# A change to a kernel

A Trainium2 kernel in raw Bass. Each change is traced through the code before it is run; then its result is given, and at the end why.

## The inputs

From the reference program:

~~~python
D_MODEL = 2048
BATCH = 1
SEQ = 256
DEPTH = 2
CTX_LEN = 256
GRID_W = 64
N_EVEN = (DEPTH + 1) // 2
N_ODD = DEPTH // 2
ADA_CHUNKS = 6
NORM_EPS = 1e-6
A_WIDTH = D_MODEL // 2
A_HEAD_DIM = 64
A_HEADS = A_WIDTH // (2 * A_HEAD_DIM)
ROPE_BASE = 10000.0
Q_BLOCK = 128
B_WIDTH = D_MODEL - A_WIDTH
B_HEAD_DIM = 64
B_HEADS = B_WIDTH // B_HEAD_DIM
DECAY_LORA = 64
ICLR_LORA = 64
GATE_LORA = 160
GN_EPS = 64e-5
B_COLS = 3 * B_WIDTH + 2 * DECAY_LORA + 2 * ICLR_LORA + GATE_LORA
IN_COLS = 3 * A_WIDTH + B_COLS
CONV_WIDTH = 31
CONV_CH = D_MODEL
D_FF = 4 * D_MODEL
kernel_name = 'hybrid_diffattn_rwkv7_conformer_dit'
~~~

The reference program's inputs, by name, type and shape:

~~~text
x: float32 [1, 256, 2048]
c: float32 [1, 2048]
ctx: float32 [1, 256, 2048]
c_ctx: float32 [2048]
ada_w: float32 [2, 2048, 12288]
ada_b: float32 [2, 12288]
norm1_g: float32 [2, 2048]
norm2_g: float32 [2, 2048]
mlp_w1: float32 [2, 2048, 8192]
mlp_w2: float32 [2, 8192, 2048]
mix_in_w: float32 [1, 2048, 6560]
mix_out_w: float32 [1, 2048, 2048]
q_norm_g: float32 [1, 64]
k_norm_g: float32 [1, 64]
lambda_q1: float32 [1, 64]
lambda_k1: float32 [1, 64]
lambda_q2: float32 [1, 64]
lambda_k2: float32 [1, 64]
subln_g: float32 [1, 128]
shift_mu: float32 [1, 3488]
decay_w0: float32 [1, 2, 1024]
decay_up: float32 [1, 2, 64, 1024]
iclr_a0: float32 [1, 2, 1024]
iclr_up: float32 [1, 2, 64, 1024]
gate_up: float32 [1, 160, 1024]
k_k: float32 [1, 1024]
k_a: float32 [1, 1024]
r_k: float32 [1, 16, 64]
gn_w: float32 [1, 1024]
gn_b: float32 [1, 1024]
conv_pw1_w: float32 [1, 2048, 4096]
conv_pw1_b: float32 [1, 4096]
conv_dw_w: float32 [1, 31, 2048]
conv_dw_b: float32 [1, 2048]
conv_ln_g: float32 [1, 2048]
conv_ln_b: float32 [1, 2048]
conv_pw2_w: float32 [1, 2048, 2048]
conv_pw2_b: float32 [1, 2048]
~~~

## The kernel

This version passes the check below. Parts that the changes do not touch are left out, as marked.

~~~python
from contextlib import ExitStack
import itertools
import numpy as np
import concourse.bass as bass
from concourse import mybir
ALU = mybir.AluOpType
ACT = mybir.ActivationFunctionType
F32 = mybir.dt.float32
F32R = mybir.dt.float32r
AX_X = mybir.AxisListType.X
P = 128
D = 2048
KT = D // P
SEQ = 256
TOK = 512
# ... lines 16 to 20 left out
HEADS = 8
HD = 64
# ... lines 23 to 29 left out
PADW = TAPS // 2
# ... lines 31 to 35 left out
HB = P // 2
# ... lines 37 to 77 left out
    def inc(self, ins):
        ins.then_inc(self.sem, 1)
        self.n += 1
# ... lines 81 to 103 left out
PE_F = 7
# ... lines 105 to 112 left out
SCAN = [[0, 1, 2, 3], [1, 0, 3, 2]]
NSTEP = 2 * len(SCAN[0])
RW_DVE = 36
class Pass:
    def __init__(self, reg, off):
        self.reg, self.off = reg, off
    def n(self, per, c=0):
        return self.reg * per + (self.off * per + c)
    def ds(self, n, first=0):
        return bass.ds(self.reg * n + (self.off * n + first), n)
    def next(self):
        return Pass(self.reg, self.off + 1)
    def last(self):
        return Pass(self.reg, self.off - 1)
# ... lines 127 to 134 left out
        sb("blk", P, P)
# ... lines 136 to 138 left out
        sb("bv", P, SEQ)
# ... lines 140 to 150 left out
        sb("t12", P, 2, TOK)
        sb("a", P, 2, TOK)
        sb("kd", P, 2, TOK)
        sb("lw", P, 2, 4, P)
        sb("ep", P, 2, 4, P + 1)
        sb("en", P, 2, 4, P + 1)
        sb("pm", P, 2, 4, 2)
# ... lines 158 to 197 left out
def build_trunk(nc, a, out):
    with ExitStack() as top:
        def sb(stack, name, shape, dt=F32):
            return stack.enter_context(nc.sbuf_tensor(name, shape, dt))
        def sem(name):
            return top.enter_context(nc.semaphore(name))
# ... lines 204 to 206 left out
        ps = top.enter_context(nc.psum_tensor("ps", [P, 8, NB], F32))
# ... lines 208 to 214 left out
        part = line[:, 2:4, :]
# ... lines 216 to 218 left out
        ident = sb(top, "ident_t", [P, P])
# ... lines 220 to 271 left out
        rw, at = rwkv_memory(nc)
        gn_std, gn_rate, mixed, gate_val = (tmpa[:, n // 2, n % 2 * SEQ:n % 2 * SEQ + SEQ] for n in range(4))
        bonus_val = [rw["bv"][:, :], line[:, 1, 0:SEQ]]
# ... lines 275 to 296 left out
        COLS = P0_ROWS + P1_ROWS + 2 * 96
# ... lines 298 to 319 left out
        def send(sp, src, n, before, between=None):
# ... lines 321 to 349 left out
        def act_ada(act, layer, col, q, slot, stored, acc):
            act.wait_ge(pe_ada, q * 4 + 4)
            act.wait_ge(ada_st, stored)
            nc.scalar.activation(part[:, slot, :], ps[:, ADA_ACC[acc], :], ACT.Copy).then_inc(ada_part, 1)
            act.wait_ge(ada_part, q + 1)
            act.dma_start(mod_d[layer, :, bass.ds(col, NB)], part[0:P:32, slot, :]).then_inc(ada_st, 16)
# ... lines 356 to 370 left out
        def pe_product(pe, m, groups, before_chunk=None, bank_free=None):
            for c in range(NCH):
# ... lines 373 to 376 left out
                for g, (stationary, wc, x_hi, x_lo, dst, opens) in enumerate(groups):
                    if c == 0 and bank_free:
                        bank_free(g)
                    for kk in range(CHUNK):
# ... lines 381 to 387 left out
                        for i, (l, r) in enumerate(seq):
                            mm = pe.matmul(dst, l, r, start=(first and i == 0 and opens), stop=(last and i == 2),
                                           skip_group_check=True)
# ... lines 391 to 409 left out
        def pe_joined(pe, m, base, before_chunk=None, bank_free=None):
            for c in range(NCH):
# ... lines 412 to 415 left out
                for j in range(4):
                    if c == 0 and j == 0:
                        bank_free()
                    for kk in range(CHUNK):
                        k = c * CHUNK + kk
                        both = xa[:, k, :, :].rearrange("p a t -> p (a t)")
                        pe.matmul(ps[:, base + j, :], split_hi[:, c, kk, j * P:(j + 1) * P], both, start=(k == 0), stop=False,
                                  skip_group_check=True)
# ... lines 424 to 449 left out
        def dve_first_columns(dve, steps, p):
            dve.wait_ge(col_ps, 2 * p + 2)
            for st in range(2):
                for o in (4 * p, 16 + 4 * p):
                    ins = nc.vector.tensor_tensor(mcol[:, 32 * st + o:32 * st + o + 4], ps[:, 6, COLS + 32 * st + o:COLS + 32 * st + o + 4],
# ... lines 455 to 457 left out
            ins.then_inc(cols_ok, 1)
# ... lines 459 to 467 left out
        def dve_first_modulate(dve, k0, k1):
            for k in range(k0, k1):
# ... lines 470 to 472 left out
                for n, sh in ((0, 32), (1, 0)):
                    ins = nc.vector.tensor_scalar(tmpa[:, k % 2, n * SEQ:(n + 1) * SEQ], xT[:, k, n * SEQ:(n + 1) * SEQ],
                                                  gcol[:, n, k:k + 1], mcol[:, sh + k:sh + k + 1], ALU.mult, ALU.add)
                ins.then_inc(tr_ts, 1)
# ... lines 477 to 507 left out
        def act_squares(act, steps, k, count, tiles=range(2)):
# ... lines 509 to 518 left out
        def dve_rdiag(dve, q, t, steps):
# ... lines 520 to 523 left out
            nc.vector.tensor_scalar(rdiag[:, t, :], ident[:, :], small[:, 8 + t:9 + t], None, ALU.mult).then_inc(norm_xn, 1)
        def dve_modulate(dve, n0, col, hi, lo, behind_first):
            g, sh = col
            for c in range(NCH):
                for n in (n0 + 2 * c, n0 + 2 * c + 1):
# ... lines 529 to 531 left out
                    for seg in range(2):
                        k = 2 * (n - n0) + seg
                        ins = nc.vector.tensor_scalar(tmpa[:, n % 2, seg * SEQ:(seg + 1) * SEQ], ps[:, n % 4, seg * SEQ:(seg + 1) * SEQ],
                                                      g[:, k:k + 1], sh[:, k:k + 1], ALU.mult, ALU.add)
                    ins.then_inc(tr_ts, 1)
# ... lines 537 to 548 left out
        def act_stats(act, q, x, xn, tiles):
            for t in range(tiles):
                ins = nc.scalar.activation(xn[:, t, :], x[:, t, :], ACT.Square, accum_out=small[:, t:t + 1])
            ins.then_inc(sig_done, 1)
# ... lines 553 to 555 left out
        def dve_scale(dve, q, steps, x, xn, tiles):
            dve.wait_ge(norm_std, q + 1)
            steps.link(nc.vector.reciprocal(small[:, 8:8 + tiles], small[:, 4:4 + tiles]))
            for t in range(tiles):
                ins = nc.vector.tensor_scalar(xn[:, t, :], x[:, t, :], small[:, 8 + t:9 + t], None, ALU.mult)
            ins.then_inc(norm_xn, 1)
# ... lines 562 to 574 left out
        def gate_bias(pool, l, c):
            pool.dma_start(gate[:, :], a["ada_b"][l:l + 1, c * D:(c + 1) * D].to_broadcast([P, D])).then_inc(gate_in, 16)
        def gate_part(pool, n, l, c, g):
# ... lines 578 to 580 left out
            pool.dma_start(gate[:, :], mod_d[l, g:g + 1, c * D:(c + 1) * D].to_broadcast([P, D]), accum_op=ALU.add).then_inc(gate_in, 16)
# ... lines 582 to 753 left out
        rws = {n: sem("rw_" + n) for n in (
            "cst", "cst2", "lora", "init", "in", "gin", "k", "sq", "nrm_ps", "nrm", "a_ps", "a", "z_ps", "lw",
            "cum_ps", "cum", "v", "prod", "tr_ps", "tr", "sc_ps", "sc", "mb", "mt_d", "mbt_ps", "mt_a", "z_lev", "zz", "tt", "th",
            "so_ps", "so", "gg_ps", "gg", "qx_ps", "o_ps", "o", "st_ps", "sp", "epi_ps", "om", "sqo", "pr",
            "g_ps", "y", "bv", "khd", "rs", "gc")}
# ... lines 759 to 761 left out
        NSC = 6
        EARLY_SC, LATE_SC = [3, 4], [[7, 5], [6, 3]]
# ... lines 764 to 778 stand in the diff
            return rw["scl"][:, :, j - 4, :, :] if j >= 4 else rw["scc"][:, :, j, :, :]
        def strict_scores(b):
            return rw["scl" if b else "scc"][:, :, :, 0, :]
        flat = lambda n: rw[n][:, :, :, :].rearrange("p d c s -> p (d c s)")
        lora_in = flat("ep").rearrange("p (j s t) -> p j s t", j=2, s=2)
        gate_rows = flat("en")[:, 0:2 * (SEQ + 2)].rearrange("p (s t) -> p s t", s=2)
        def rwkv_pool(pool, steps, first):
            R = rw["rkv"]
            def load_inputs(x):
                pool.wait_ge(rws["v"], x.n(1, 1))
                pool.wait_ge(rws["z_ps"], x.n(2, 2))
                pool.wait_ge(rws["a_ps"], x.n(2, 2))
                steps.inc_now()
                for j, r0 in ((1, AW), (2, 2 * AW)):
                    pool.dma_start(R[:, j, :, 1:SEQ + 1], rwkv_d[x.ds(P, r0), :].rearrange("p (s t) -> p s t", s=2)).then_inc(rws["in"], 16)
                pool.dma_start(R[:, 0, 1, 1:SEQ + 1], rwkv_d[x.ds(P), SEQ:TOK]).then_inc(rws["in"], 16)
                pool.dma_start(rw["wup"][0:HD, :, :], a["decay_up"][0].rearrange("d r n -> r d n")[:, :, x.ds(P)]).then_inc(rws["in"], 16)
                pool.dma_start(rw["aup"][:, :], a["iclr_up"][0].rearrange("d r n -> (d r) n")[:, x.ds(P)]).then_inc(rws["in"], 16)
                pool.dma_start(rw["wup"][HD:HD + 1, :, :], a["decay_w0"][:, :, x.ds(P)]).then_inc(rws["in"], 16)
# ... lines 798 to 805 left out
            W, G, T = rws, nc.gpsimd, rw["table"]
            pool.wait_ge(W["cst"], 64)
            t12, kd, o = rw["t12"], rw["kd"], rw["o"]
# ... lines 809 to 811 left out
            def normalised(x):
                pool.wait_ge(W["rs"], x.n(2, 2))
                steps.link(G.tensor_tensor(mixed, o[:, :], gn_rate, ALU.mult))
                steps.link(G.tensor_scalar(mixed, mixed, column(x, C_GW), column(x, C_GB), ALU.mult, ALU.add))
                pool.wait_ge(W["bv"], x.n(1, 1))
                steps.link(G.tensor_tensor(mixed, mixed, bonus_val[x.off % 2], ALU.add))
            def gated(x):
# ... lines 819 to 826 stand in the diff
                pool.wait_ge(W["pr"], x.n(1, 1))
            def shifted(x, n, src, tmp, dst):
                steps.link(G.tensor_tensor(tmp, src[..., 0:SEQ], src[..., 2:SEQ + 2], ALU.add))
                steps.link(G.tensor_scalar(tmp, tmp, column(x, C_HR + n), None, ALU.mult))
                steps.link(G.tensor_scalar(dst, src[..., 1:SEQ + 1], column(x, C_OR + n), None, ALU.mult))
                return G.tensor_tensor(dst, dst, tmp, ALU.add)
# ... lines 833 to 836 left out
                pool.wait_ge(W["k"], x.n(1, 1))
            stage_end(pool, 2)
# ... lines 839 to 853 stand in the diff
                        gate_part(pool, 0, 0, 2, g)
        def act_lora_loads(act):
            for j, r0 in enumerate((WL0, AL0)):
                act.dma_start(lora_in[:, j, :, 1:SEQ + 1], rwkv_d[r0:r0 + P, :].rearrange("p (s t) -> p s t", s=2)).then_inc(rws["lora"], 16)
            act.dma_start(gate_rows[:, 0, 1:SEQ + 1], rwkv_d[GL0:GL0 + P, SEQ:TOK]).then_inc(rws["lora"], 16)
            act.dma_start(gate_rows[0:32, 1, 1:SEQ + 1], rwkv_d[GL0 + P:GL0 + GATE, SEQ:TOK]).then_inc(rws["lora"], 16)
        def act_lora_squash(act):
            W = rws
            act.wait_ge(W["init"], 1)
            nc.scalar.activation(rw["th"][:, 0, :], rw["t12"][:, 0, :], ACT.Tanh).then_inc(W["cst2"], 1)
# ... lines 864 to 866 left out
            nc.scalar.activation(rw["sg"][:, 0, :], rw["t12"][:, 1, 0:SEQ], ACT.Sigmoid).then_inc(W["cst2"], 1)
            nc.scalar.activation(rw["sg"][0:32, 1, :], rw["t12"][0:32, 1, SEQ:TOK], ACT.Sigmoid).then_inc(W["cst2"], 1)
# ... lines 869 to 878 left out
        def rwkv_act(act, steps, attention):
            W, T = rws, rw["table"]
            four = lambda b: ps[:, b, :].rearrange("p (t s) -> p t s", t=4)
            def key_squares(x):
                act.wait_ge(W["k"], x.n(1, 1))
                nc.scalar.activation(rw["t12"][:, 0, :], rw["k"][:, :], ACT.Square, scale=T[:, x.off, C_KK:C_KK + 1]).then_inc(W["sq"], 1)
            def rates(x):
                for d in range(2):
                    act.wait_ge(W["a_ps"], x.n(2, d + 3))
                    nc.scalar.activation(rw["a"][:, d, :], ps[:, prep_bank(x, "a", d), :], ACT.Sigmoid,
                                         bias=T[:, x.off, C_A0 + d:C_A0 + d + 1]).then_inc(W["a"], 1)
            def decays(x, ds=range(2)):
                for d in ds:
                    act.wait_ge(W["z_ps"], x.n(2, d + 3))
                    nc.scalar.activation(rw["lw"][:, d, :, :], four(prep_bank(x, "z", d)), ACT.Sigmoid).then_inc(W["lw"], 1)
            def key_norm(x):
                act.wait_ge(W["nrm_ps"], x.n(1, 1))
                nc.scalar.activation(rw["t12"][:, 1, :], ps[:, prep_bank(x, "norm"), :], ACT.Sqrt).then_inc(W["nrm"], 1)
            def exponentials(x, ns):
# ... lines 898 to 903 stand in the diff
            def turned(x):
                for n, dst in enumerate([rw["vt"][:, :, :], rw["kht"][:, 0, :, :], rw["bht"][:, 0, :, :],
# ... lines 906 to 908 left out
            def deviation_squares(x):
                act.wait_ge(W["om"], x.n(1, 1))
# ... lines 911 to 916 stand in the diff
                nc.scalar.activation(gate_val, ps[:, EPI, 0:SEQ], ACT.Copy).then_inc(W["gc"], 1)
            def level_values(x, k):
# ... lines 919 to 923 left out
            def turned_keys(x, s):
                act.wait_ge(W["so_ps"], x.n(8, s + 1))
                nc.scalar.activation(rw["rx"][:, s:NSTEP:2, :, 1, :], ps[:, KEYB[s], :].rearrange("p (c h k) -> p c h k", h=2, k=HD),
                                     ACT.Copy).then_inc(W["so"], 1)
            def value_inputs(x, b):
                act.wait_ge(W["so_ps"], x.n(8, 3 + b))
                nc.scalar.activation(rw["rx"][:, 4 * b:4 * b + 4, :, 0, :], ps[:, VALB[b], :].rearrange("p (j h k) -> p j h k", h=2, k=HD),
                                     ACT.Copy).then_inc(W["so"], 1)
            def solutions(x, p):
                act.wait_ge(W["so_ps"], x.n(8, 5 + p))
# ... lines 934 to 940 stand in the diff
            def state(x, j):
                act.wait_ge(W["st_ps"], x.n(NST, j + 1))
                o = slice(j * HD, (j + 1) * HD)
# ... lines 944 to 994 stand in the diff
            def norm_and_exponentials():
                key_norm(p0)
                exponentials(p0, range(4))
            def first_rates():
                key_squares(p0)
                rates(p0)
            attention(first_rates, lambda: decays(p0), norm_and_exponentials)
# ... lines 1002 to 1033 left out
        def dve_lora(dve, steps, part):
# ... lines 1035 to 1042 left out
            if part == 0:
                dve.wait_ge(W["lora"], 64)
                shift(two(rw["t12"][:, 0, :]), lora_in[:, 0, :, :], two(kd0), cur[:, 0:1], cur[:, 4:5]).then_inc(W["init"], 1)
# ... lines 1046 to 1052 left out
            else:
                shift(rw["t12"][0:32, 1, SEQ:TOK], gate_rows[0:32, 1, :], kd0[0:32, 0:SEQ], cur[0:32, 3:4], cur[0:32, 7:8]).then_inc(W["init"], 1)
# ... lines 1055 to 1059 left out
        def rwkv_dve(dve, steps, attention):
            W = rws
            V = nc.vector
            R, T, cur = rw["rkv"], rw["table"], rw["cur"]
            two = lambda x: x.rearrange("p (s t) -> p s t", s=2)
            kd0 = rw["kd"][:, 0, :]
# ... lines 1066 to 1073 stand in the diff
            def shift_half(dst, n):
                steps.wait()
                steps.inc(V.tensor_scalar(dst, dst, cur[:, C_HR + n:C_HR + n + 1], None, ALU.mult))
# ... lines 1077 to 1080 left out
            def current(x):
                steps.link(V.tensor_copy(cur[:, :], T[:, x.ds(1), :].rearrange("p a c -> p (a c)")))
                dve.wait_ge(W["in"], x.n(96, 96))
# ... lines 1084 to 1097 left out
            def shift_value(x, part):
                if part == 0:
                    steps.wait()
                    shift_sum(two(kd1), R[:, 2, :, :])
                elif part == 1:
                    shift_half(two(kd1), 2)
                else:
                    shift_mix(two(rw["v"][:, :]), R[:, 2, :, :], two(kd1), 2).then_inc(W["v"], 1)
            def decayed_keys(x, part):
                if part == 0:
                    dve.wait_ge(W["k"], x.n(1, 1))
                    dve.wait_ge(W["v"], x.n(1, 2))
                    dve.wait_ge(W["a"], x.n(2, 2))
                    steps.inc(V.tensor_scalar(rw["kd"][:, :, :], rw["a"][:, :, :], cur[:, C_KA:C_KA + 1], cur[:, C_OKA:C_OKA + 1], ALU.mult, ALU.add))
                else:
                    steps.wait()
                    kb = rw["k"][:, :].rearrange("p (o t) -> p o t", o=1).to_broadcast([P, 2, TOK])
                    steps.inc(V.tensor_tensor(rw["kd"][:, :, :], rw["kd"][:, :, :], kb, ALU.mult))
            def key_scale(x, h):
                if h == 0:
                    dve.wait_ge(W["nrm"], x.n(1, 1))
# ... lines 1119 to 1129 left out
            def scaled_keys(x, d):
                dve.wait_ge(W["cum"], x.n(4, 2 * d + 2))
                en = rw["en"][:, d, :, IN[d]:IN[d] + P]
                steps.inc(V.tensor_tensor(rw["kh"][:, d, :, :], four(rw["kd"][:, d, :]), en, ALU.mult))
                steps.wait()
                V.tensor_tensor(rw["bh"][:, d, :, :], four(rw["a"][:, d, :]), en, ALU.mult).then_inc(W["khd"], 1)
            def scaled_queries(x):
                for d in range(2):
                    ins = V.tensor_tensor(rw["kx"][:, d, 0:2, 0, :], two(rw["kk"][:, 0:SEQ]), rw["ep"][:, d, 0:2, EX[d]:EX[d] + P], ALU.mult)
                    if d == 0:
                        steps.link(ins)
                ins.then_inc(W["prod"], 1)
            def late_queries(x):
                for d in range(2):
                    ep = rw["ep"][:, d, :, :]
                    steps.inc(V.tensor_tensor(rw["kx"][:, d, 2:4, 0, :], two(rw["kk"][:, SEQ:TOK]), ep[:, 2:4, EX[d]:EX[d] + P], ALU.mult))
                    if d == 1:
                        steps.wait()
                    ins = V.tensor_tensor(rw["kx"][:, d, 2:4, 1, :], two(rw["r"][:, :]), ep[:, 2:4, IN[d]:IN[d] + P], ALU.mult)
# ... lines 1149 to 1160 stand in the diff
                    dve.wait_ge(W["sc_ps"], x.n(NSC, h + 1))
                    V.tensor_tensor(rw["scc"][:, h, :, :, :].rearrange("p (c s) q t -> p c s (q t)", s=2),
# ... lines 1163 to 1181 left out
            def solved(x, b):
                dve.wait_ge(W["z_lev"], x.n(NS, NS - 1 + b))
                eye = rw["eye"][:, :].rearrange("p (o s) -> p o s", o=1).to_broadcast([P, 8, HB])
                V.tensor_tensor(rw["tt"][:, b, :, :], ps[:, ZB[b], :].rearrange("p (j s) -> p j s", s=HB), eye, ALU.add).then_inc(W["tt"], 1)
            def centred(x):
                dve.wait_ge(W["epi_ps"], x.n(3, 2))
# ... lines 1188 to 1190 left out
            def group_scale(x, h):
                dve.wait_ge(W["sqo"], x.n(2, 2))
                V.reciprocal(gn_rate[:, h * P:(h + 1) * P], gn_std[:, h * P:(h + 1) * P]).then_inc(W["rs"], 1)
# ... lines 1194 to 1196 left out
            def affine(x):
                steps.wait()
                steps.inc(V.tensor_scalar(mixed, mixed, T[:, x.off, C_GW:C_GW + 1], T[:, x.off, C_GB:C_GB + 1], ALU.mult, ALU.add))
            def with_bonus(x):
                steps.wait()
                dve.wait_ge(W["bv"], x.n(1, 1))
                steps.inc(V.tensor_tensor(mixed, mixed, bonus_val[x.off % 2], ALU.add))
            def gated(x):
                dve.wait_ge(W["g_ps"], x.n(1, 2))
# ... lines 1206 to 1212 stand in the diff
                if not first:
                    centred(x.last())
                for c in range(2):
                    for h in range(2):
# ... lines 1217 to 1229 stand in the diff
                dve.wait_ge(W["qx_ps"], x.n(1, 1))
                for r in range(2):
                    q = rw["kx"][:, :, 2:4, 1, own_half(r)]
# ... lines 1233 to 1253 stand in the diff
                    dve.wait_ge(W["y"], x.n(1, 1))
                for h in range(2):
                    steps.inc(V.tensor_copy(rw["o"][own_half(h), :], ps[own_half(h), OB[h], 0:SEQ]))
                steps.wait()
                for h in range(2):
                    cross = lambda b: b.rearrange("p (t q s) -> p t q s", t=2, q=2)[:, :, 1 - h, :]
                    o = cross(rw["o"][own_half(h), :])
                    V.tensor_tensor(o, o, cross(ps[own_half(h), OB[1 - h], 0:SEQ]), ALU.add).then_inc(W["o"], 1)
# ... lines 1262 to 1288 left out
                steps.inc(V.tensor_copy(rw["eye"][own_half(h), :], ident[own_half(h), own_half(h)]))
# ... lines 1290 to 1306 left out
        def rwkv_pe(pe, attention):
            W = rws
            R = rw
            half = lambda h: slice(h * HD, (h + 1) * HD)
            def rates(x, d, bank_free=None):
# ... lines 1312 to 1322 stand in the diff
                mm.then_inc(W["z_ps"], 1)
# ... lines 1324 to 1340 stand in the diff
                mm.then_inc(W["cum_ps"], 1)
            def turn(x, n):
# ... lines 1343 to 1351 left out
            def early_scores(x):
                pe.wait_ge(W["prod"], x.n(2, 1))
# ... lines 1354 to 1363 left out
            def late_scores(x, c):
                if c == 0:
                    pe.wait_ge(W["prod"], x.n(2, 2))
# ... lines 1367 to 1369 left out
                for s in range(2):
                    for d in range(2):
                        t, q = place(d, 4 + 2 * c + s)
                        for h in range(2):
                            out = ps[q, LATE_SC[c][h], s * 2 * P:(s + 1) * 2 * P].rearrange("p (b t) -> p b t", b=4)
                            rhs = R["kx"][half(h), d, t, :, q]
                            pe.matmul(out[:, 0:4:2, :], R["bh"][half(h), d, t, q], rhs, start=True, stop=True)
# ... lines 1377 to 1386 stand in the diff
                if k < NT_DVE:
                    pe.wait_ge(W["mt_d"], x.n(NT_DVE, k + 1))
# ... lines 1389 to 1398 left out
            def turn_last(x, b):
                pe.wait_ge(W["mb"], x.n(NT_DVE, NT_DVE - 1 + b))
                pe.wait_ge(W["so"], x.n(8, 4))
                for j in range(8):
                    for e in range(2):
                        h = own_half(e)
                        mm = pe.matmul(ps[h, MB[b], j * HB:(j + 1) * HB], R["mb"][h, b, j, :], ident[h, h], start=(j == 0), stop=True,
                                       skip_group_check=True)
                mm.then_inc(W["mbt_ps"], 1)
            def mean(x):
                pe.wait_ge(W["o"], x.n(4, 4))
                pe.matmul(ps[:, EPI, 0:SEQ], R["blk"][:, :], R["o"][:, :], start=True, stop=True).then_inc(W["epi_ps"], 1)
            def variance(x):
                pe.wait_ge(W["sqo"], x.n(2, 1))
# ... lines 1413 to 1450 stand in the diff
                for c in range(4):
                    for r in range(2):
                        d = (s + r) % 2
# ... lines 1454 to 1460 stand in the diff
                            t, q = place(d, j)
                            o = (2 * (j % 4) + h) * HD
                            mm = pe.matmul(ps[q, VALB[b], o:o + HD], scores_at(j)[q, h, 1, :], R["vt"][q, t, half(h)], start=True, stop=True)
                mm.then_inc(W["so_ps"], 1)
            def solutions(x, p):
                if p == 0:
                    pe.wait_ge(W["so"], x.n(8, 4))
                if p % 2 == 0:
                    pe.wait_ge(W["tt"], x.n(2, p // 2 + 1))
                for j in (2 * p, 2 * p + 1):
                    for h in range(2):
                        for d in range(2):
                            q = place(d, j)[1]
                            o = (2 * (j % 2) + h) * P
# ... lines 1475 to 1486 stand in the diff
                    for h in range(2):
                        for d in range(2):
                            t, q = place(d, j)
                            mm = pe.matmul(ps[half(h), GB[d], (j - 1) * HD:j * HD], R["uw"][q, j, h, 1, :], R["bht"][q, d, t, half(h)],
                                           start=False, stop=True, skip_group_check=True)
                return mm
            def additions(x, js):
                for j in js:
                    for part in range(2):
                        for h in range(2):
                            for d in range(2):
                                t, q = place(d, j)
                                l, r = ((R["kht"][q, d, t, half(h)], R["vt"][q, t, half(h)]), (R["bht"][q, d, t, half(h)], R["uw"][q, j, h, 0, :]))[part]
                                mm = pe.matmul(ps[half(h), SB[d], j * HD:(j + 1) * HD], l, r, start=(j == 0 and part == 0), stop=(part == 1),
                                               skip_group_check=True)
                return mm
            def state(x, j):
                pe.wait_ge(W["sp"], x.n(NST, j))
# ... lines 1505 to 1529 left out
            def inner_outputs(x, j):
                for part in range(2):
                    for h in range(2):
                        for d in range(2):
                            t, q = place(d, j)
                            l, r = ((R["vt"][q, t, half(h)], 3), (R["uw"][q, j, h, 0, :], 2))[part]
                            rows = q.start // HB
                            mm = pe.matmul(output_columns(d, j, h, rows), l, scores_at(j)[q, h, r, :],
                                           start=(part == 0 and j == 4), stop=(part == 1), skip_group_check=True)
# ... lines 1539 to 1591 stand in the diff
                pe.wait_ge(W["cst2"], 4)
                pe.wait_ge(W["init"], 2)
                pe.wait_ge(W["cst"], 64)
                rates(p0, 0, lambda: pe.wait_ge(at_e, 4 * HEADS))
                rates(p0, 1)
            def first_decays():
                decays(p0, 0)
# ... lines 1599 to 1741 left out
        def act_rest(act, steps):
# ... lines 1743 to 1758 left out
            def norm(q, tr0, m):
# ... lines 1760 to 1789 left out
            def tap_weights(f, taps):
                for t in taps:
                    ins = nc.scalar.activation(tap_weight(f, t), sel[:, :], ACT.Copy, scale=dwc[:, KT - PE_F + f, t:t + 1])
                    if t == TAPS - 1:
                        ins.then_inc(tap_w, 1)
            for n in range(8):
# ... lines 1796 to 1801 left out
                for j in range(4):
                    src = ps[:, 4 + 2 * (n % 2) + j // 2, (j % 2) * SEQ:(j % 2 + 1) * SEQ]
                    bias = col_of("pw1b", (n % 2) * KT + 4 * b + j)
                    if n % 2 == 0:
                        ins = nc.scalar.activation(quad(tmpa[:, :, :])[:, j, :], src, ACT.Identity, bias=bias)
                    else:
                        ins = nc.scalar.activation(gpad[:, 4 * b + j, PADW:PADW + SEQ], src, ACT.Sigmoid, bias=bias)
                ins.then_inc(act_ps, 1)
# ... lines 1810 to 1850 left out
        def dve_rest(dve, steps):
# ... lines 1852 to 1909 left out
            def norm(q, tr0, o, m):
# ... lines 1911 to 1963 left out
            def tap(f, t):
                x, wt = gpad[:, f, t:t + SEQ], dwc[:, f, t:t + 1]
                if t == 0:
                    ins = V.tensor_scalar(cu[:, f, :], x, wt, col_of("dwb", f), ALU.mult, ALU.add)
                else:
                    dve.wait_ge(steps.sem, done[f])
                    ins = V.scalar_tensor_tensor(out=cu[:, f, :], in0=x, scalar=wt, in1=cu[:, f, :], op0=ALU.mult, op1=ALU.add)
# ... lines 1971 to 2036 left out
        def pe_rest(pe):
# ... lines 2038 to 2151 left out
            pe.matmul(ps[:, 6, SEQ:2 * SEQ], ones[:, :], tmpa[:, 1, 0:SEQ], start=True, stop=True, skip_group_check=True).then_inc(ln_ps, 1)
# ... lines 2153 to 2157 left out
            pe.matmul(ps[:, 7, SEQ:2 * SEQ], ones[:, :], tmpa[:, 1, SEQ:2 * SEQ], start=True, stop=True, skip_group_check=True).then_inc(ln_ps, 1)
# ... lines 2159 to 2180 left out
        def _(sp):
            sp.dma_start(cvec[:, 0, :], a["c"].rearrange("a (p k) -> p (a k)", k=KT)).then_inc(cv_in, 16)
            sp.dma_start(cvec[:, 1, :], a["c_ctx"].rearrange("(p k) -> p k", k=KT)).then_inc(cv_in, 16)
            sp.dma_start(ident[:, :], a["ident"]).then_inc(cst_in, 16)
# ... lines 2185 to 2212 left out
        def _(pool):
# ... lines 2214 to 2229 left out
            pool.dma_start(gain_k, a["k_norm_g"].to_broadcast([P, HD])).then_inc(at_cst, 16)
# ... lines 2231 to 2257 left out
        def _(act):
# ... lines 2259 to 2313 left out
            A = at
# ... lines 2315 to 2319 left out
            def exponentials(i, ns):
                for n in ns:
                    act.wait_ge(at_mx, i * 4 + (n + 1))
                    if i:
                        act.wait_ge(at_p, i * 2)
                    nc.scalar.activation(A["e"][:, n, :], ps[:, SC_BANKS[n], :], ACT.Exp, scale=HD ** -0.5,
                                         bias=A["st"][:, 28 + n:29 + n], accum_out=A["st"][:, 32 + n:33 + n]).then_inc(at_e, 1)
# ... lines 2327 to 2377 left out
        def _(dve):
# ... lines 2379 to 2438 left out
            A = at
# ... lines 2440 to 2511 left out
        def _(pe):
# ... lines 2513 to 2558 left out
            A = at
# ... lines 2560 to 2659 left out
~~~

## The check

Each version is built for the chip and then run in the instruction-level simulator with its race detector on. The run must end, and the outputs must be finite and agree with the reference within bounds. A version can fail by a data race, a semaphore race, a deadlock, NaN or inf, wrong values, a read of memory that it has not written, or a refusal by the build. The simulator fills memory that was never written with NaN and refuses most reads of bytes that still belong to an earlier tile.

## Change 1, to the kernel above

~~~diff
--- before.py
+++ after.py
@@ -764,15 +764,15 @@
         own_half = lambda d: slice(d * HB, (d + 1) * HB)
         TRB = [3, 4, 5, 6, 7]
         EPI = 2
-        PREP = dict(norm=2, a=[7, 2], z=[7, 2], cum=[7, 2, 7, 2])
+        PREP = dict(norm=3, a=[1, 1], z=[4, 7], cum=[5, 3, 6, 5])
         FIRST_PREP = dict(norm=2, a=[2, 7], z=[2, 7], cum=[7, 2, 7, 2])
         def prep_bank(x, kind, n=0):
             banks = (FIRST_PREP if x.off == 0 else PREP)[kind]
             return banks if kind == "norm" else banks[n]
-        KEYB, VALB, SOLB = [3, 5], [6, 4], [5, 6, 3, 4]
-        GB, SB, QB, OB = [0, 1], [5, 6], [3, 4], [0, 1]
+        KEYB, VALB, SOLB = [5, 3], [6, 4], [5, 6, 3, 4]
+        GB, SB, QB, OB = [7, 2], [5, 6], [3, 4], [0, 1]
         NST = NSTEP - 1
-        LAT = [False, False, True, True]
+        ST, EN = [0, P], [P, 0]
         def place(d, j):
             return SCAN[d][j // 2], own_half((j + d) % 2)
         def scores_at(j):
@@ -819,8 +819,13 @@
                 pool.wait_ge(W["gc"], x.n(1, 1))
                 G.tensor_tensor(yT[:, HEADS + x.off, :], mixed, gate_val, ALU.mult).then_inc(W["y"], 1)
                 pool.wait_ge(W["y"], x.n(1, 2))
+            def chunk_decays(x):
+                pool.wait_ge(W["prod"], x.n(2, 2))
+                for c in range(3):
+                    for d in range(2):
+                        steps.inc(G.tensor_tensor(rw["pm"][:, d, c, 0:1], rw["ep"][:, d, SCAN[d][c], EN[d]:EN[d] + 1],
+                                                  rw["en"][:, d, SCAN[d][c + 1], ST[d]:ST[d] + 1], ALU.mult))
             def bonus_rows(x):
-                pool.wait_ge(W["prod"], x.n(2, 2))
                 steps.link(G.tensor_tensor(bonus, kd[:, 0, SEQ:TOK], kd[:, 1, SEQ:TOK], ALU.add))
                 steps.link(G.tensor_scalar(bonus, bonus, column(x, C_RK), None, ALU.mult))
                 G.tensor_tensor(bonus, bonus, rw["r"][:, :], ALU.mult).then_inc(W["pr"], 1)
@@ -839,15 +844,16 @@
             load_inputs(Pass(0, 1))
             for i in range(HEADS):
                 x = Pass(0, i)
+                chunk_decays(x)
                 bonus_rows(x)
                 if i + 1 < HEADS:
                     shifted_rows(x.next())
                 load_gate_up(x)
+                if i + 2 < HEADS:
+                    load_inputs(Pass(0, i + 2))
                 if i:
                     normalised(x.last())
                     gated(x.last())
-                if i + 2 < HEADS:
-                    load_inputs(Pass(0, i + 2))
                 if i == HEADS - 2:
                     gate_bias(pool, 0, 2)
                     for g in range(4):
@@ -898,6 +904,8 @@
                 for n in ns:
                     d, pr = n // 2, n % 2
                     act.wait_ge(W["cum_ps"], x.n(4, n + 1))
+                    if x.off:
+                        act.wait_ge(W["pr"], x.last().n(1, 1))
                     src = ps[:, prep_bank(x, "cum", n), 0:2 * (P + 1)].rearrange("p (t s) -> p t s", t=2)
                     nc.scalar.activation(rw["ep"][:, d, 2 * pr:2 * pr + 2, :], src, ACT.Exp, scale=-C_DECAY)
                     nc.scalar.activation(rw["en"][:, d, 2 * pr:2 * pr + 2, :], src, ACT.Exp, scale=C_DECAY).then_inc(W["cum"], 1)
@@ -911,6 +919,8 @@
                 nc.scalar.activation(rw["t12"][:, 0, 0:SEQ], rw["o"][:, :], ACT.Square).then_inc(W["sqo"], 1)
             def deviation(x):
                 act.wait_ge(W["epi_ps"], x.n(3, 3))
+                if x.off < HEADS - 1:
+                    act.wait_ge(W["bv"], x.next().n(1, 1))
                 nc.scalar.activation(gn_std, ps[:, EPI, SEQ:TOK], ACT.Sqrt, scale=1.0 / HD, bias=epsc[:, 1:2]).then_inc(W["sqo"], 1)
             def gate_values(x):
                 act.wait_ge(W["g_ps"], x.n(1, 2))
@@ -934,7 +944,7 @@
                 nc.scalar.activation(rw["uw"][:, 2 * p:2 * p + 2, :, :, :].rearrange("p j h q k -> p (j h q k)"), ps[:, SOLB[p], :],
                                      ACT.Copy).then_inc(W["so"], 1)
             def transitions(x):
-                act.wait_ge(W["gg_ps"], x.n(3, 3))
+                act.wait_ge(W["gg_ps"], x.n(4, 4))
                 for d in range(2):
                     nc.scalar.activation(rw["gg"][:, d, :, :], ps[:, GB[d], 0:(NST - 1) * HD].rearrange("p (j k) -> p j k", k=HD),
                                          ACT.Copy).then_inc(W["gg"], 1)
@@ -944,51 +954,48 @@
                 if j % 2 == 0:
                     nc.scalar.activation(rw["sp"][:, j, :, :], ps[:, SB[0]:SB[1] + 1, o], ACT.Copy).then_inc(W["sp"], 1)
                 else:
-                    act.wait_ge(W["bv"], x.n(1, 1))
+                    act.wait_ge(W["pr"], x.n(1, 1))
                     for d in range(2):
                         ins = nc.scalar.activation(rw["sp"][:, j, d, :], ps[:, SB[d], o], ACT.Copy, scale=rw["pm"][:, d, j // 2, 0:1])
                     ins.then_inc(W["sp"], 1)
             def inverse(x, first, last):
+                if not last:
+                    rates(x.next())
+                if not first:
+                    deviation_squares(x.last())
+                if not last:
+                    decays(x.next())
                 for k in range(NT_DVE):
                     level_values(x, k)
-                    if k == 3 and not first:
-                        gate_values(x.last())
+                    if k == 0:
+                        turned_keys(x, 0)
+                    elif k == 1:
+                        turned_keys(x, 1)
+                        if not first:
+                            gate_values(x.last())
+                    elif k == 2:
+                        value_inputs(x, 0)
+                    elif k == 3:
+                        value_inputs(x, 1)
+                    if 4 <= k < 8 and not last:
+                        exponentials(x.next(), (k - 4,))
                     if k == 7 and not last:
                         key_squares(x.next())
-                    if k in (5, 6):
-                        turned_keys(x, k - 5)
-                    elif k in (7, 8):
-                        value_inputs(x, k - 7)
                     if k >= NT_DVE - 2:
                         last_turned(x, k - (NT_DVE - 2))
-            def scan(x, last):
-                solutions(x, 0)
-                solutions(x, 1)
+                if not first:
+                    deviation(x.last())
                 if not last:
                     key_norm(x.next())
-                solutions(x, 2)
-                solutions(x, 3)
-                if not last:
-                    rates(x.next())
+            def scan(x, last):
+                for p in range(4):
+                    solutions(x, p)
                 transitions(x)
                 for j in range(NST):
                     state(x, j)
-                    if last:
-                        continue
-                    if j == 0:
-                        decays(x.next(), [0])
-                    elif j == 1:
-                        decays(x.next(), [1])
-                    elif j == 2:
-                        exponentials(x.next(), (0, 1))
-                    elif j in (3, 4):
-                        exponentials(x.next(), (j - 1,))
                 if not last:
                     turned(x.next())
             def body(x, first, last):
-                if not first:
-                    deviation_squares(x.last())
-                    deviation(x.last())
                 inverse(x, first, last)
                 scan(x, last)
             p0 = Pass(0, 0)
@@ -1066,8 +1073,6 @@
             t12 = rw["t12"]
             four = lambda x: x.rearrange("p (t s) -> p t s", t=4)
             EX, IN = [0, 1], [1, 0]
-            ST, EN = [0, P], [P, 0]
-            sp = rw["sp"]
             kd1 = rw["kd"][:, 1, :]
             def shift_sum(dst, src):
                 steps.inc(V.tensor_tensor(dst, src[..., 0:SEQ], src[..., 2:SEQ + 2], ALU.add))
@@ -1149,12 +1154,6 @@
                     if d == 0:
                         steps.inc(ins)
                 ins.then_inc(W["prod"], 1)
-            def chunk_decays(x):
-                for c in range(3):
-                    for d in range(2):
-                        ins = V.tensor_tensor(rw["pm"][:, d, c, 0:1], rw["ep"][:, d, SCAN[d][c], EN[d]:EN[d] + 1],
-                                              rw["en"][:, d, SCAN[d][c + 1], ST[d]:ST[d] + 1], ALU.mult)
-                        steps.inc(ins)
             def mask_early(x):
                 m = rw["smask"][:, :, 0:2 * HB].rearrange("p (o s) n -> p o s n", o=1).to_broadcast([P, 2, 2, 2 * HB])
                 for h in range(2):
@@ -1206,7 +1205,7 @@
                 V.tensor_tensor(yT[:, HEADS + x.off, :], mixed, ps[:, EPI, 0:SEQ], ALU.mult).then_inc(W["y"], 1)
             def bonus_values(x):
                 dve.wait_ge(W["epi_ps"], x.n(3, 1))
-                V.tensor_tensor(bonus_val[x.off % 2], ps[:, EPI, SEQ:TOK], rw["v"][:, SEQ:TOK], ALU.mult).then_inc(W["bv"], 1)
+                V.tensor_tensor(bonus_val[x.off % 2], ps[:, EPI, 0:SEQ], rw["v"][:, SEQ:TOK], ALU.mult).then_inc(W["bv"], 1)
             def inverse(x, first, last):
                 mask_early(x)
                 masked(x, 0)
@@ -1217,13 +1216,14 @@
                         mask_late(x, c, h)
                 for k in range(1, NS):
                     masked(x, k)
-                chunk_decays(x)
                 bonus_values(x)
                 if not last:
-                    current(x.next())
-                if not first:
-                    group_scale(x.last(), 0)
-                    group_scale(x.last(), 1)
+                    n = x.next()
+                    current(n)
+                    dve.wait_ge(W["bv"], x.n(1, 1))
+                    dve.wait_ge(W["k"], n.n(1, 1))
+                    for part in range(3):
+                        shift_value(n, part)
                 solved(x, 0)
                 solved(x, 1)
             def late_corrections(x):
@@ -1233,21 +1233,23 @@
                     V.tensor_tensor(q, ps[:, QB[r], 0:4 * HB].rearrange("p (d t s) -> p d t s", d=2, t=2), q, ALU.add).then_inc(W["o"], 1)
             def scan(x, first, last):
                 if last:
+                    group_scales(x, first)
                     late_corrections(x)
                     return
                 n = x.next()
-                dve.wait_ge(W["bv"], x.n(1, 1))
-                dve.wait_ge(W["k"], n.n(1, 1))
-                for part in range(3):
-                    shift_value(n, part)
+                decayed_keys(n, 0)
+                decayed_keys(n, 1)
+                group_scales(x, first)
                 key_scale(n, 0)
                 key_scale(n, 1)
-                decayed_keys(n, 0)
-                decayed_keys(n, 1)
                 unit_keys(n)
                 late_corrections(x)
                 unit_rates(n)
                 scaled_keys(n, 0)
+            def group_scales(x, first):
+                if not first:
+                    group_scale(x.last(), 0)
+                    group_scale(x.last(), 1)
             def outputs(x):
                 dve.wait_ge(W["o_ps"], x.n(1, 1))
                 if x.off:
@@ -1312,11 +1314,14 @@
                 pe.wait_ge(W["in"], x.n(96, 96))
                 if bank_free:
                     bank_free()
-                if d and x.off:
-                    pe.wait_ge(W["nrm"], x.n(1, 1))
+                if x.off and d == 0:
+                    pe.wait_ge(W["o"], x.n(4) - 4)
+                elif x.off:
+                    pe.wait_ge(W["a"], x.n(2, 1))
                 pe.matmul(ps[:, prep_bank(x, "a", d), :], R["aup"][half(d), :], R["al"][half(d), :], start=True, stop=True).then_inc(W["a_ps"], 1)
             def decays(x, d):
-                pe.wait_ge(W["a"], x.n(2, d + 1))
+                if not x.off:
+                    pe.wait_ge(W["a"], x.n(2, d + 1))
                 for t in range(4):
                     mm = pe.matmul(ps[:, prep_bank(x, "z", d), t * P:(t + 1) * P], R["th"][0:HD + 1, d, t * P:(t + 1) * P], R["wup"][0:HD + 1, d, :],
                                    start=True, stop=True)
@@ -1324,17 +1329,23 @@
             def key_norm(x):
                 pe.wait_ge(W["sq"], x.n(1, 1))
                 if x.off:
-                    pe.wait_ge(W["bv"], x.last().n(1, 1))
+                    pe.wait_ge(W["cum"], x.n(4, 2))
                 else:
                     pe.wait_ge(W["lw"], x.n(2, 1))
                 pe.matmul(ps[:, prep_bank(x, "norm"), :], R["blk"][:, :], R["t12"][:, 0, :], start=True, stop=True).then_inc(W["nrm_ps"], 1)
             def decay_sums(x, n):
                 d, pr = n // 2, n % 2
-                pe.wait_ge(W["lw"], x.n(2, 2))
-                if n == 1:
-                    pe.wait_ge(W["nrm"], x.n(1, 1))
-                if n >= 2:
-                    pe.wait_ge(W["cum"], x.n(4, n - 1))
+                pe.wait_ge(W["lw"], x.n(2, 2 if x.off == 0 else d + 1))
+                if x.off:
+                    if n < 3:
+                        pe.wait_ge(W["so"], x.last().n(8, n + 1))
+                    else:
+                        pe.wait_ge(W["cum"], x.n(4, 1))
+                else:
+                    if n == 1:
+                        pe.wait_ge(W["nrm"], x.n(1, 1))
+                    if n >= 2:
+                        pe.wait_ge(W["cum"], x.n(4, n - 1))
                 for e in range(2):
                     mm = pe.matmul(ps[:, prep_bank(x, "cum", n), e * (P + 1):(e + 1) * (P + 1)], R["lw"][:, d, 2 * pr + e, :], R["tri"][:, d, :],
                                    start=True, stop=True)
@@ -1377,10 +1388,12 @@
                             mm = pe.matmul(out[:, 1:4:2, :], R["kh"][half(h), d, t, q], rhs, start=True, stop=True)
                             if (s, d) == (1, 1):
                                 mm.then_inc(W["sc_ps"], 1)
-            def opened(x, b, first):
+            def opened(x, b, first, last):
                 pe.wait_ge(W["sc"], x.n(NSC, 6 if b else 2))
                 if not first:
                     pe.wait_ge(W["o"], x.last().n(4, 4))
+                if b and not last:
+                    pe.wait_ge(W["a"], x.next().n(2, 2))
                 pe.matmul(ps[:, ZB[b], :], ident[:, :], strict_scores(b), start=True, stop=False, skip_group_check=True)
             def update(x, k):
                 b = k % 2
@@ -1413,38 +1426,52 @@
                 pe.matmul(ps[:, EPI, SEQ:TOK], R["blk"][:, :], R["t12"][:, 0, 0:SEQ], start=True, stop=True).then_inc(W["epi_ps"], 1)
             def gates(x):
                 pe.wait_ge(W["gin"], x.n(32, 32))
-                pe.wait_ge(W["sqo"], x.n(2, 2))
+                pe.wait_ge(W["sqo"], x.n(2, 1))
                 pe.matmul(ps[:, EPI, 0:SEQ], R["gup"][:, 0, :], R["sg"][:, 0, :], start=True, stop=False)
                 pe.matmul(ps[:, EPI, 0:SEQ], R["gup"][0:32, 1, :], R["sg"][0:32, 1, :], start=False, stop=True).then_inc(W["g_ps"], 1)
             def bonus(x, first):
                 pe.wait_ge(W["pr"], x.n(1, 1))
                 if not first:
                     pe.wait_ge(W["gc"], x.n(1))
-                pe.matmul(ps[:, EPI, SEQ:TOK], R["blk"][:, :], R["t12"][:, 1, 0:SEQ], start=True, stop=True).then_inc(W["epi_ps"], 1)
-            def inverse(x, first):
+                pe.matmul(ps[:, EPI, 0:SEQ], R["blk"][:, :], R["t12"][:, 1, 0:SEQ], start=True, stop=True).then_inc(W["epi_ps"], 1)
+            def inverse(x, first, last):
                 early_scores(x)
+                if not last:
+                    rates(x.next(), 0)
                 late_scores(x, 0)
                 if not first:
                     mean(x.last())
                 late_scores(x, 1)
-                opened(x, 0, first)
+                if not last:
+                    rates(x.next(), 1)
+                opened(x, 0, first, last)
                 update(x, 0)
                 if not first:
                     variance(x.last())
-                opened(x, 1, first)
+                if not last:
+                    decays(x.next(), 0)
+                opened(x, 1, first, last)
+                if not last:
+                    decays(x.next(), 1)
+                turned_keys(x, 0)
                 for k in range(1, NS):
                     if k >= NT_DVE:
                         turn_last(x, k - NT_DVE)
                     if k < NT_DVE:
                         update(x, k)
-                    if k == 1 and not first:
-                        gates(x.last())
+                    if k == 1:
+                        turned_keys(x, 1)
+                        if not first:
+                            gates(x.last())
+                    elif k in (2, 3):
+                        value_inputs(x, k - 2, last)
+                    elif 4 <= k < 8 and not last:
+                        decay_sums(x.next(), k - 4)
                     elif k == 8:
                         bonus(x, first)
-                    if k in (6, 7):
-                        turned_keys(x, k - 6)
-                    elif k in (8, 9):
-                        value_inputs(x, k - 8)
+                        kept_states(x, 0, last)
+                    elif k == 9 and not last:
+                        key_norm(x.next())
                 update(x, NS - 2)
                 update(x, NS - 1)
             def turned_keys(x, s):
@@ -1454,7 +1481,9 @@
                         t, q = place(d, 2 * c + s)
                         mm = pe.matmul(ps[q, KEYB[s], c * P:(c + 1) * P], R["kx"][:, d, t, 0, q], ident[:, :], start=True, stop=True)
                 mm.then_inc(W["so_ps"], 1)
-            def value_inputs(x, b):
+            def value_inputs(x, b, last):
+                if b and not last:
+                    pe.wait_ge(W["lw"], x.next().n(2, 1))
                 for j in range(4 * b, 4 * b + 4):
                     for h in range(2):
                         for d in range(2):
@@ -1475,12 +1504,16 @@
                             mm = pe.matmul(ps[q, SOLB[p], o:o + P], R["tt"][q, j // 4, 4 * h + j % 4, :],
                                            R["rx"][q, j, h, :, :].rearrange("p q k -> p (q k)"), start=True, stop=True)
                 mm.then_inc(W["so_ps"], 1)
-            def kept_states(x):
-                for d in range(2):
-                    for h in range(2):
-                        eyes = R["eye"][half(h), :].rearrange("p (o s) -> p o s", o=1).to_broadcast([HD, NST - 1, HD])
-                        mm = pe.matmul(ps[half(h), GB[d], 0:(NST - 1) * HD].rearrange("p (j k) -> p j k", k=HD), ident[half(h), half(h)], eyes,
-                                       start=True, stop=False, skip_group_check=True)
+            def kept_states(x, d, last):
+                if d == 0 and not last:
+                    pe.wait_ge(W["lw"], x.next().n(2, 2))
+                if d == 1:
+                    pe.wait_ge(W["bv"], x.n(1, 1))
+                    pe.wait_ge(W["sqo"], x.n(2))
+                for h in range(2):
+                    eyes = R["eye"][half(h), :].rearrange("p (o s) -> p o s", o=1).to_broadcast([HD, NST - 1, HD])
+                    mm = pe.matmul(ps[half(h), GB[d], 0:(NST - 1) * HD].rearrange("p (j k) -> p j k", k=HD), ident[half(h), half(h)], eyes,
+                                   start=True, stop=False, skip_group_check=True)
                 mm.then_inc(W["gg_ps"], 1)
             def transitions(x, js):
                 for j in js:
@@ -1539,53 +1572,39 @@
             def scan(x, last):
                 solutions(x, 0)
                 solutions(x, 1)
+                kept_states(x, 1, last)
                 if not last:
-                    key_norm(x.next())
+                    pe.wait_ge(W["nrm"], x.next().n(1, 1))
                 solutions(x, 2)
                 solutions(x, 3)
-                if not last:
-                    rates(x.next(), 0)
-                kept_states(x)
                 pe.wait_ge(W["so"], x.n(8, 6))
-                pe.wait_ge(W["gg_ps"], x.n(3, 1))
+                pe.wait_ge(W["gg_ps"], x.n(4, 2))
                 additions(x, (0, 2))
                 transitions(x, (1, 3))
-                if not last:
-                    rates(x.next(), 1)
                 pe.wait_ge(W["so"], x.n(8, 8))
                 additions(x, (4, 6))
                 transitions(x, (5,)).then_inc(W["gg_ps"], 1)
                 late_corrections(x)
-                pe.wait_ge(W["gg_ps"], x.n(3, 2))
+                pe.wait_ge(W["gg_ps"], x.n(4, 3))
                 transitions(x, (2, 4, 6)).then_inc(W["gg_ps"], 1)
                 additions(x, (1, 3, 5)).then_inc(W["st_ps"], 1)
-                if not last:
-                    decays(x.next(), 0)
+                inner_outputs(x, 4)
                 pe.wait_ge(W["gg"], x.n(2, 2))
                 for j in range(1, NST):
                     state(x, j)
-                    if j < 5:
-                        inner_outputs(x, 3 + j)
+                    if j < 4:
+                        inner_outputs(x, 4 + j)
                     if j == 4:
                         pe.wait_ge(W["o"], x.n(4, 2))
                     if j >= 4:
                         state_outputs(x, j)
-                    if last:
-                        continue
-                    if j == 1:
-                        decays(x.next(), 1)
-                    elif j == 2:
-                        decay_sums(x.next(), 0)
-                        decay_sums(x.next(), 1)
-                    elif j < 5:
-                        decay_sums(x.next(), j - 1)
                 pe.wait_ge(W["sp"], x.n(NST, NST))
                 state_outputs(x, NST).then_inc(W["o_ps"], 1)
                 if not last:
                     for n in range(5):
                         turn(x.next(), n)
             def body(x, first, last):
-                inverse(x, first)
+                inverse(x, first, last)
                 scan(x, last)
             p0, p7 = Pass(0, 0), Pass(0, HEADS - 1)
             def first_rates():
~~~

### Trace

1. The hunks in order.
- Constants: `PREP` becomes norm=3, a=[1,1], z=[4,7], cum=[5,3,6,5]. `KEYB`=[5,3], `GB`=[7,2]; `LAT` goes, and `ST`, `EN` move up.
- Pool: `chunk_decays` (writes `pm`, reads `ep`, `en`) moves here from DVE. `load_inputs(i+2)` moves ahead of `normalised`.
- ACT: `exponentials` gains a `pr` wait, `deviation` a `bv` wait. `transitions` counts `gg_ps` by 4, `state` waits on `pr`, and `inverse`, `scan` and `body` are reordered.
- DVE: `bonus_values` reads `EPI` columns 0:SEQ. `shift_value` moves into `inverse` and `group_scale` into `scan`.
- PE: changed waits in `rates`, `decays`, `key_norm`, `decay_sums`, `opened` and `value_inputs`. `gates` waits for `sqo` `x.n(2, 1)` instead of `x.n(2, 2)`. `bonus` writes 0:SEQ, `kept_states` splits by d, and the loop is reordered.

2. Is bank 1 free for the rates of the next pass? `rates(next, 0)` waits `o >= x.n(4) - 4`. For next = 1 that is 0; for next = 4 it is 12, for next = 7 it is 24. Each pass adds 4 to `o`: two from `late_corrections` and two from `outputs`. At next = 4, 12 means passes 0 to 2 are out of banks 0 and 1. `rates(next, 1)` waits for the first ACT read, `a` `n(2,1)`, and `opened(x, 1)` waits for `a` `n(2,2)`. At next = 1, `early_scores` waits on `prod` first, which DVE raises ahead of the pass, after its `stage_end`. This reuse is ordered.

3. Are banks 4 and 7 free for `decays(next)`? `EARLY_SC` is [3,4], and `opened(x, 0)` waited `sc` 2, after which `decays(next, 0)` writes bank 4. Bank 7 comes from `LATE_SC`; `opened(x, 1)` waits `sc` 6 before `decays(next, 1)`. `value_inputs` b=1 on bank 4 waits `lw` `n(2,1)`, and `kept_states(x, 0)` on bank 7 waits `lw` `n(2,2)`. Both match the ACT reads.

4. Do the sums collide with the keys and values? `cum` 0, 1, 2 lie on banks 5, 3, 6 and wait for `so` 1, 2, 3 of the current pass. Those are `KEYB[0]`=5, `KEYB[1]`=3 and `VALB[0]`=6. `cum` 3 returns to bank 5 after `cum` 1. `key_norm` on bank 3 waits `cum` 2. `solutions(x, 2)` on bank 3 follows a wait on `nrm`. `solutions(x, 0)` on bank 5 waits `tt`; ACT issues `exponentials(next, (3,))` at k=7, ahead of the later level values that `tt` depends on. The banks of `MB` are left out, so nothing is claimed for them.

5. Can ACT overwrite `ep` and `en` while Pool still forms `pm`? ACT waits `pr` of the current pass. Pool's `chunk_decays` increments the step semaphore for six products, and `bonus_rows` then passes through `steps.link` twice before `pr`. `chunk_decays` itself waits `prod` `x.n(2, 2)`, so DVE's last query reads also precede `pr`. `pm` is written for c=0,1,2 and read at `j // 2` for j=1,3,5, the same three entries. The body of `link` is left out; on its use as a chained wait, the overwrite is ordered.
The older `pm` values are safe too: `prod` of pass i comes after `outputs(i-1)`, which waits `o_ps`, raised after the last `sp`.

6. Can Pool's new order deadlock? At i=3, `load_inputs(5)` waits `v >= 6`, which with the initial increment is pass 4's value. DVE makes it in `inverse` of pass 3 after `bv` of pass 3 and `k` of pass 4. Pool issued its `bonus_rows(3)` and `shifted_rows(4)` earlier. `bv` needs PE's `bonus`, which needs `gc` of pass 2, which needs gate weights loaded in iteration 2. None needs `normalised(2)`. No cycle appears; at i=6 and 7 there is no load.

7. The `gg_ps` counts: `kept_states` 0 gives 1 and `kept_states` 1 gives 2. The two `transitions` groups give 3 and 4. PE waits 2 and 3, and ACT waits 4. They agree.

8. `t12`: `deviation_squares` writes row 0 and `variance` reads it. `key_squares` at k=7 follows level values of PE updates issued after `variance`. ACT's `key_norm` writes row 1 after `nrm_ps`, whose matmul follows `bonus` on PE. The Trainium skill's TensorE page states that matmuls complete in program order, so the bonus read is over.

9. Bank 2 inside the loop. PE order for the finished pass is `mean`, `variance`, `gates` (columns 0:SEQ), then `bonus` (0:SEQ) after `gc`. Can ACT's `deviation`, which reads `ps[:, EPI, SEQ:TOK]`, overlap a PE write of 0:SEQ? The new line waits `bv` of the next pass. For pass 0 that is `bv >= 2`, for pass 6 it is 8, and so `gates` and `bonus` are done and DVE has read. `kept_states(x, 1)` on bank 2 waits both `bv` of x and `sqo >= x.n(2)`, so the deviation read is done. In the loop the bank has one user at a time.

10. Bank 2 for pass 7. `deviation` has `if x.off < HEADS - 1`, and with off=7, 7 < 7 is false, so only `epi_ps >= 24` (3 per pass) remains. That count is reached by `variance(7)`. `gates(7)` formerly waited `sqo >= 16`, which `deviation(7)` itself raises; it now waits `sqo >= 15`, which `deviation_squares` raises. `variance` needs that same 15. Hence, once `variance` has issued, `gates` has nothing left to wait for but `gin`, loaded long before.

11. Could the last gates come earlier than the variance? The old wait on 16 needs the variance result first, so in the passing code `gates(7)` must follow `variance(7)` on the PE queue, and no hunk touches the tail. The tail's own lines are left out. With what is printed, ACT starts reading bank 2 columns 256:512 when `variance` completes, and PE writes bank 2 columns 0:256 with two matmuls right behind it, all four quadrants in both. Nothing printed orders ACT's read against these writes in either direction.

12. Are disjoint columns enough? The Trainium skill's PSUM page says two engines on one bank and quadrant at once collide even at different columns, and that the guard must go by bank. So the removed order matters although the bytes differ. On pass 7 the `bv` wait does not replace it.

13. Weighing. The waits, counts and buffers traced for passes 0 to 6 close; the banks of `MB` stay open. The exposed pair is `gates(7)` against `deviation(7)` in bank 2, where a wait of 16 became 15 and the substitute wait exempts the last pass. Timing puts the two side by side. A wait in the unprinted tail is the main way this could be wrong. The forecast is a PSUM bank conflict between PE and ACT in the epilogue of the last pass.

Verdict before the run: it fails with a data race (chance of passing: 36 in 100).

### Result

The version failed with a data race.

~~~text
PsumBankConflict: PSUM bank conflict (core 0): Activation READ(ps) and the earlier PE WRITE(ps) both use PSUM bank 2, partitions 0-31, and nothing orders them: the earlier instruction is PE instruction #7651 and engine Activation is only synchronized with PE instructions through #7650.
Prior Instruction I-20193 :  PE Matmult wait:S[rw_sqo]>=15 out=[dt.float32@ps_set+1024:[[4096, 128], [1, 256]]] in=[dt.float32@rw_sg_set:[[512, 128], [1, 256]], dt.float32@rw_gup_set:[[256, 128], [1, 128]]] start_tensor_calc=True stop_tensor_calc=False tile_size=(128, 128) tile_position=(0, 0) 
Current Instruction I-4425 : ACT Activation wait:S[rw_epi_ps]>=24 out=[dt.float32@tmpa_set:[[1024, 128], [1, 256]]] in=[dt.float32@ps_set+1280:[[4096, 128], [1, 256]], dt.float32@epsc_set+1:[[2, 128], [1, 1]], 0.015625, 0] func=ActivationFunctionType.Sqrt  update:S[rw_sqo]++1
~~~

## Trying a fix

Steps 10 to 13 found it. The PE matmul #7651 with `rw_sqo`>=15, from `rw_sg` to bank 2 at +1024, is the first of `gates(7)`. The Activation Sqrt with `rw_epi_ps`>=24, reading +1280, is `deviation(7)`. PE is known to ACT only through #7650.

~~~diff
--- before.py
+++ after.py
@@ -1427,5 +1427,5 @@
             def gates(x):
                 pe.wait_ge(W["gin"], x.n(32, 32))
-                pe.wait_ge(W["sqo"], x.n(2, 1))
+                pe.wait_ge(W["sqo"], x.n(2, 2 if x.off == HEADS - 1 else 1))
                 pe.matmul(ps[:, EPI, 0:SEQ], R["gup"][:, 0, :], R["sg"][:, 0, :], start=True, stop=False)
                 pe.matmul(ps[:, EPI, 0:SEQ], R["gup"][0:32, 1, :], R["sg"][0:32, 1, :], start=False, stop=True).then_inc(W["g_ps"], 1)
~~~

On pass 7 `gates` again waits for `sqo` 16, raised by `deviation(7)`, so the bank 2 read ends before the writes. No cycle arises: that deviation needs only `epi_ps` 24 from `variance(7)`, and the former kernel used the same wait. Passes 0 to 6 keep 1, since their `deviation` waits for a `bv` that follows `gates`. The left-out tail may hide a later fault. Chance of passing: 85 in 100.

The patched version passed the check.

The run confirms that the pair is ordered and that nothing behind it fails the check; the patched version was not run on a chip. The patch cures the fault. On pass 7 it puts back the old wait, so the gate matmuls come after the `deviation` read. Passes 0 to 6 keep the change's order. A wait for `g_ps` in `deviation` on pass 7 would be another place to mend; it is untried.

## Why change 1 failed

The deciding rule is in the message and in the Trainium skill's PSUM page: two engines must be ordered per bank and quadrant, even at different columns. Before the change `gates` waited for the count that `deviation` itself raises, so the read was over before the write on each pass, the last included. By that page an overlap on a chip raises an error and gives readers wrong data, so a chip is exposed too (not run).

The trace in hindsight. The forecast of a data race was right. Steps 10 to 12 decided it: the lowered wait, the guard that exempts off = 7, and the bank rule at disjoint columns. Step 11 rested on the left-out tail, and the message settles that no wait there orders the pair. Step 5 rested on the unprinted body of `link` and on where `late_queries` is called. Step 4 left the `MB` banks open. Step 9 lists `bonus` under the finished pass, but the loop calls `bonus(x, first)` for the current pass; the order on the PE queue is as listed. The patched version keeps these arrangements and passed, which answers those doubts for the simulator only.

To carry over. When a change reverses the order in which two engines use one PSUM bank and guards the new wait with a pass condition, check the exempted pass: some wait must order the two there as well, in one direction or the other, by bank and quadrant and not by column.
